# A change to a kernel

A Trainium2 kernel in Tile. Each change is traced through the code before it is run; then its result is given, and at the end why.

## The reference

~~~python
import numpy as np
def setup_inputs():
    batch = 256
    channels = 256
    length = 4096
    return {
        "x": np.random.randn(batch, channels, length).astype(np.float32),
        "eps": np.float32(1e-5),
    }
def reference(x: np.ndarray, eps: np.float32) -> np.ndarray:
    mean = np.mean(x, axis=2, keepdims=True)
    var = np.var(x, axis=2, keepdims=True)
    return ((x - mean) / np.sqrt(var + eps)).astype(np.float32)
import numpy as _np_drawn
_drawn = setup_inputs
def setup_inputs():
    _np_drawn.random.seed(60284312)
    return _drawn()
~~~

## The kernel

This version passes the check below.

~~~python
from contextlib import ExitStack
import concourse.bass as bass
import concourse.tile as tile
from concourse import bass_utils, mybir
from concourse._compat import with_exitstack
@with_exitstack
def kernel_body(
    ctx: ExitStack,
    tc: tile.TileContext,
    x: bass.AP,
    eps: bass.AP,
    out: bass.AP,
):
    nc = tc.nc
    fp32 = mybir.dt.float32
    AX = mybir.AxisListType
    AF = mybir.ActivationFunctionType
    ALU = mybir.AluOpType
    P = 128
    K = 4
    BUFS = 3
    Q = 3072
    x_flat = x.flatten_outer_dims()
    out_flat = out.flatten_outer_dims()
    n, d = x_flat.shape
    assert n % (P * K) == 0 and d & (d - 1) == 0
    ntiles = n // (P * K)
    x_t = x_flat.rearrange("(t p k) d -> t p k d", p=P, k=K)
    out_t = out_flat.rearrange("(t p k) d -> t p k d", p=P, k=K)
    assert ntiles == 128
    half = K // 2
    pool = ctx.enter_context(tc.tile_pool(name="pool", bufs=1))
    psum = ctx.enter_context(tc.tile_pool(name="psum", bufs=1, space=bass.MemoryType.PSUM))
    eps_tile = pool.tile([P, 1], fp32)
    junk = psum.tile([P, d], fp32)
    X = [pool.tile([P, K, d], fp32, name=f"x{s}") for s in range(BUFS)]
    mean, ss, std, rstd, nbias = (
        [pool.tile([P, K], fp32, name=f"{name}{s}") for s in range(BUFS)]
        for name in ("mean", "ss", "std", "rstd", "nbias")
    )
    loaded = [nc.alloc_semaphore(f"loaded{s}") for s in range(BUFS + 1)]
    stored = [nc.alloc_semaphore(f"stored{s}") for s in range(BUFS + 1)]
    own_v = nc.alloc_semaphore("own_v")
    own_a = nc.alloc_semaphore("own_a")
    means = nc.alloc_semaphore("means")
    stds = nc.alloc_semaphore("stds")
    scaled = nc.alloc_semaphore("scaled")
    done = [nc.alloc_semaphore(f"done{s}") for s in range(BUFS + 1)]
    ready = nc.alloc_semaphore("ready")
    probed = nc.alloc_semaphore("probed")
    def take(engine, sem, count):
        engine.wait_ge(sem, count)
        engine.sem_clear(sem)
    V, A, S = nc.vector, nc.scalar, nc.sync
    def vector_tile(s, r0=0, k=K, ld=None, dn=None):
        x = X[s]
        ld = loaded[s] if ld is None else ld
        dn = done[s] if dn is None else dn
        own = 0
        def mine(instruction):
            nonlocal own
            own += 1
            return instruction.then_inc(own_v, 1)
        if ld:
            take(V, ld, 16)
        for r in range(r0, r0 + k):
            V.tensor_scalar(
                out=x[:, r, :], in0=x[:, r, :], scalar1=1.0 / d, scalar2=None, op0=ALU.mult, op1=ALU.add,
                accum_out=mean[s][:, r : r + 1],
            ).then_inc(means, 1)
        for b in range(r0, r0 + k, 2):
            c = slice(b, b + 2)
            final = b == r0 + k - 2
            if final:
                take(V, stds, (b - r0) // 2 + 1)
            else:
                V.wait_ge(stds, (b - r0) // 2 + 1)
            mine(V.reciprocal(out=rstd[s][:, c], in_=std[s][:, c]))
            V.wait_ge(own_v, own)
            mine(V.scalar_tensor_tensor(
                out=nbias[s][:, c], in0=mean[s][:, c], scalar=-1.0 / d, in1=rstd[s][:, c], op0=ALU.mult, op1=ALU.mult
            ))
            if final:
                take(V, own_v, own)
            else:
                V.wait_ge(own_v, own)
            if final:
                V.sem_inc(scaled, 1)
            for r in range(b, b + 2):
                c = slice(r, r + 1)
                f = slice(Q, d) if r == r0 + k - 1 else slice(0, d)
                V.tensor_scalar(
                    out=x[:, r, f], in0=x[:, r, f], scalar1=rstd[s][:, c], scalar2=nbias[s][:, c],
                    op0=ALU.mult, op1=ALU.add,
                ).then_inc(dn, 1)
    def scalar_tile(s, r0=0, k=K, ld=None, dn=None):
        x = X[s]
        dn = done[s] if dn is None else dn
        last = r0 + k - 1
        own = 0
        def mine(instruction):
            nonlocal own
            own += 1
            return instruction.then_inc(own_a, 1)
        for r in range(r0, last + 1):
            c = slice(r, r + 1)
            if own:
                A.wait_ge(own_a, own)
            if r == last:
                take(A, means, k)
            else:
                A.wait_ge(means, r - r0 + 1)
            mine(A.activation(
                out=junk, in_=x[:, r, :], func=AF.Square, bias=mean[s][:, c], scale=-float(d), accum_out=ss[s][:, c]
            ))
            if (r - r0) % 2:
                c = slice(r - 1, r + 1)
                if r == last:
                    take(A, own_a, own)
                else:
                    A.wait_ge(own_a, own)
                A.activation(
                    out=std[s][:, c], in_=ss[s][:, c], func=AF.Sqrt, bias=eps_tile, scale=1.0 / d**3
                ).then_inc(stds, 1)
        c = slice(last, last + 1)
        take(A, scaled, 1)
        A.activation(
            out=x[:, last, :Q], in_=x[:, last, :Q], func=AF.Identity, bias=nbias[s][:, c], scale=rstd[s][:, c]
        ).then_inc(dn, 1)
    def rows_of(ap, t):
        if isinstance(t, int):
            return ap[t]
        first, period, count, i = t
        ap = ap[first : first + period * (count - 1) + 1 : period]
        return ap[bass.ds(i, 1)].rearrange("o p k d -> p (o k) d")
    def store(s, t):
        take(S, done[s], K + 1)
        S.dma_start(out=rows_of(out_t, t), in_=X[s][:, :, :]).then_inc(stored[s], 16)
    def load(s, t, wait=True):
        if wait:
            take(S, stored[s], 16)
        S.dma_start(out=X[s][:, :, :], in_=rows_of(x_t, t)).then_inc(loaded[s], 16)
    def half_of(h):
        return slice(h * half, (h + 1) * half)
    def second(sems, s, h):
        return sems[BUFS] if h else sems[s]
    def store_half(s, t, h):
        r = half_of(h)
        take(S, second(done, s, h), half + 1)
        S.dma_start(out=out_t[t][:, r, :], in_=X[s][:, r, :]).then_inc(second(stored, s, h), 16)
    def halves(tile_fn, s, first):
        for h in range(2):
            ld = second(loaded, s, h) if first or h == 0 else False
            tile_fn(s, h * half, half, ld, second(done, s, h))
    last = ntiles - 1
    rounds = (ntiles - 5) // BUFS
    L0 = 2
    with tc.tile_critical():
        for h in range(2):
            r = half_of(h)
            S.dma_start(out=X[0][:, r, :], in_=x_t[0][:, r, :]).then_inc(second(loaded, 0, h), 16)
        load(1, 1, wait=False)
        store_half(0, 0, 0)
        store_half(0, 0, 1)
        load(2, 2, wait=False)
        store(1, 1)
        take(S, stored[BUFS], 16)
        load(0, 3)
        with S.Fori(0, rounds) as i:
            for t in range(L0, L0 + BUFS):
                store(t % BUFS, (t, BUFS, rounds, i))
                load((t + 2) % BUFS, (t + 2, BUFS, rounds, i))
        load(last % BUFS, last)
        store((last - 2) % BUFS, last - 2)
        store((last - 1) % BUFS, last - 1)
        store_half(last % BUFS, last, 0)
        store_half(last % BUFS, last, 1)
        take(S, stored[(last - 2) % BUFS], 16)
        for p in range(1, 16):
            e = slice(0, 128 + 8 * p)
            S.dma_start(out=out_t[last - 2][:p, 0, e], in_=X[(last - 2) % BUFS][:p, 0, e]).then_inc(probed, 16)
            take(S, probed, 16)
        for s in ((last - 1) % BUFS, last % BUFS, BUFS):
            take(S, stored[s], 16)
        V.memset(eps_tile, eps / d**2).then_inc(ready, 1)
        halves(vector_tile, 0, True)
        vector_tile(1)
        with V.Fori(0, rounds) as i:
            for j in range(BUFS):
                vector_tile((L0 + j) % BUFS)
        vector_tile((last - 2) % BUFS)
        vector_tile((last - 1) % BUFS)
        halves(vector_tile, last % BUFS, False)
        take(A, ready, 1)
        halves(scalar_tile, 0, True)
        scalar_tile(1)
        with A.Fori(0, rounds) as i:
            for j in range(BUFS):
                scalar_tile((L0 + j) % BUFS)
        scalar_tile((last - 2) % BUFS)
        scalar_tile((last - 1) % BUFS)
        halves(scalar_tile, last % BUFS, False)
_INS = ['x', 'eps']
_OUTS = [((256, 256, 4096), 'float32')]
_NUMBERS = {'eps': 9.999999747378752e-06}
def kernel(**inputs):
    import numpy as _np
    import concourse.bacc as _bacc
    import concourse.tile as _tile
    from concourse import mybir as _mybir
    from concourse.bass_utils import run_bass_kernel_spmd as _run
    nc = _bacc.Bacc("TRN2", target_bir_lowering=False, num_devices=1)
    arrays, args = {}, []
    for name in _INS:
        if name in _NUMBERS:
            args.append(_NUMBERS[name])
            continue
        a = _np.ascontiguousarray(inputs[name])
        if a.dtype.kind in "iu":
            a = a.astype(_np.int64)
        arrays[f"in_{name}_dram"] = a
        args.append(nc.dram_tensor(f"in_{name}_dram", a.shape, _mybir.dt.from_np(a.dtype), kind="ExternalInput").ap())
    for i, (shape, dtype) in enumerate(_OUTS):
        dt = _mybir.dt.from_np(_np.dtype(dtype))
        args.append(nc.dram_tensor(f"out_{i}_dram", shape, dt, kind="ExternalOutput").ap())
    with _tile.TileContext(nc) as tc:
        kernel_body(tc, *args)
    r = _run(nc, [arrays], core_ids=[0])
    got = tuple(r.results[0][f"out_{i}_dram"] for i in range(len(_OUTS)))
    return got[0]
~~~

## The check

Each version is built for the chip and then run in the instruction-level simulator with its race detector on. The run must end, and the outputs must be finite and agree with the reference within bounds. A version can fail by a data race, a semaphore race, a deadlock, NaN or inf, wrong values, a read of memory that it has not written, or a refusal by the build. The simulator fills memory that was never written with NaN and refuses most reads of bytes that still belong to an earlier tile. Tile gives a tile its slot at its first write; tiles of one tag take their slots in the order in which the code first writes them, while other ready work may be reordered; a deadlock over slots is found when the kernel is built.

## Change 1, to the kernel above

~~~diff
--- before.py
+++ after.py
@@ -179,7 +179,7 @@
         for p in range(1, 16):
             e = slice(0, 128 + 8 * p)
             S.dma_start(out=out_t[last - 2][:p, 0, e], in_=X[(last - 2) % BUFS][:p, 0, e]).then_inc(probed, 16)
-            take(S, probed, 16)
+        take(S, probed, 15 * 16)
         for s in ((last - 1) % BUFS, last % BUFS, BUFS):
             take(S, stored[s], 16)
         V.memset(eps_tile, eps / d**2).then_inc(ready, 1)
~~~

### Trace

1. The diff has one hunk, in the tail of the `S` queue.
   - `take(S, probed, 16)` leaves the loop body of `for p in range(1, 16)`, and `take(S, probed, 15 * 16)` now follows the loop.
   - It touches semaphore `probed`, SBUF buffer `X[(last - 2) % BUFS]` as a source, and DRAM `out_t[last - 2]` as a destination. No shape, slot or PSUM bank changes.

2. Indices. `ntiles` = 65536 / 512 = 128, so `last` = 127 and `last - 2` = 125, with slot 125 % 3 = 2. `rounds` = 123 // 3 = 41. The loop stores tiles 2 to 124 and loads tiles 4 to 126. After it, `load(last % BUFS, last)` puts tile 127 in slot 1. The tail stores tile 125 from slot 2, tile 126 from slot 0 and tile 127 from slot 1.

3. Does the first probe DMA overlap the full store of tile 125? The line `take(S, stored[(last - 2) % BUFS], 16)` waits for `stored[2]` to reach 16 before p = 1 is issued. The store inside the loop for tile 122 also used `stored[2]`, but that value was consumed by the `take` in the load of tile 125. The full 16 therefore belongs to the store of tile 125, whose data has landed. This pair is ordered.

4. Can the source change under the probes? Slot 2 holds tile 125. The store's `take(S, done[s], K + 1)` consumed five increments: rows 0 to 3 from `V` (row 3 only from column 3072) and columns up to 3072 of row 3 from `A`. No later load targets slot 2, and the last tiles of `V` and `A` use slots 0 and 1. The probes only read the slot, and reads against reads are harmless.

5. Can the single wait be met early, or never? The 15 DMAs each add 16, giving 240, and the wait is for 240. Nothing else increments `probed`. A value of 240 needs every increment from all 15 DMAs, so no partial mixture meets it. The clear in `take` comes after all increments and no later one exists. The count is reachable, so there is no hang and no ambiguous wait. The earlier version reached 16 and cleared each time; the new form has no intermediate wait that could be met by the wrong DMA.

6. Are the destinations disjoint? Each writes `out_t[last - 2][:p, 0, e]` with `e = slice(0, 128 + 8 * p)`.
   - p = 1: partition 0, columns 0 to 135.
   - p = 2: partitions 0 to 1, columns 0 to 143.
   - p = 8: partitions 0 to 7, columns 0 to 191.
   - p = 15: partitions 0 to 14, columns 0 to 247.

   Every rectangle contains the one before it. All 15 write the 136 floats of partition 0, row 0, so each pair of DMAs overlaps in DRAM.

7. What orders p = 1 against p = 2 after the change? Before, `take(S, probed, 16)` stood between them and waited for the full increment. Now `S` issues them back to back with no wait between. Both sit on the SP queue, but issue order there is not completion order. The Trainium skill, in its DMA page, says that two DMAs through the same engine are not ordered: a later one may complete while an earlier one has not finished writing, and nothing orders DMAs across the 16 engines. The number of engines also varies here: by the rule for k, p = 2 can use two engines and p = 15 can use fifteen. The final wait for 240 comes after all of them and orders none against another.

8. Would values be wrong? Each probe copies the same finished bytes from slot 2 that the full store already wrote, so any landing order leaves the same result. The values stay right and finite, and the fault is only the unordered write against write.

9. The remaining tail: the loop over `(last - 1) % BUFS`, `last % BUFS` and `BUFS` takes `stored[0]`, `stored[1]` and `stored[3]`. Tile 126, the first half of 127 and the second half increment them once each. Those stores go to other tiles of `out`, apart from tile 125. `V` and `A` streams are untouched.

10. Weighing: semaphore counts, reads and values hold. The one fault is the overlapping DRAM writes of p = 1 to 15 in flight together, present on every schedule since no wait stands between them. The forecast is a data race reported at the second probe DMA against the first. The remaining doubt is whether the detector orders DMAs of one queue.

Verdict before the run: it fails with a data race (chance of passing: 13 in 100).

### Result

The version failed with a data race.

~~~text
RaceCondition: Single-core race (core 0)
WRITE(out_0_dram) without proper synchronization with prior op WRITE(out_0_dram) that updates probed to 16, but this WRITE only waited on probed >= 0. Both are SDMA packets (numbered per (queue, engine) ring, over the whole run, in the order their producers registered them): prior is packets on HWDGE queue of SP (qSPDynamicHW) engines 0 (#259 on engine 0); current is packets on HWDGE queue of SP (qSPDynamicHW) engines 0,1 (#260 on engine 0): same ring (engine 0), but no packet from #259 up to (not including) #260 carries DMB or WB, and a bit on the later packet itself orders nothing before it. [cut]
Prior Instruction I-143 :  SP DMACopy out=[dt.float32@out_0_dram_set+262144000:[[136, 1], [1, 136]]] in=[dt.float32@x2_65_set:[[16384, 1], [1, 136]]] queue=qSPDynamicHW mode=Copy oob_is_err=True cce_op=AluOpType.bypass single_packet=False ant_dge_precooked=True  update:S[probed]+=16
Current Instruction I-144 :  SP DMACopy out=[dt.float32@out_0_dram_set+262144000:[[16384, 2], [1, 144]]] in=[dt.float32@x2_65_set:[[16384, 2], [1, 144]]] queue=qSPDynamicHW mode=Copy oob_is_err=True cce_op=AluOpType.bypass single_packet=False ant_dge_precooked=True  update:S[probed]+=16
~~~

## Trying a fix

Steps 6, 7 and 10 found this fault. I-143 is the probe with p = 1 (136 columns), I-144 the one with p = 2 (two partitions, 144 columns). Both start at `out_0_dram_set+262144000`, and I-144 waited only on `probed >= 0`. With only the single wait for 240 after the loop, the destinations must be disjoint.

~~~diff
--- before.py
+++ after.py
@@ -178,5 +178,5 @@
         take(S, stored[(last - 2) % BUFS], 16)
         for p in range(1, 16):
-            e = slice(0, 128 + 8 * p)
+            e = slice(256 * p, 256 * p + 128 + 8 * p)
             S.dma_start(out=out_t[last - 2][:p, 0, e], in_=X[(last - 2) % BUFS][:p, 0, e]).then_inc(probed, 16)
         take(S, probed, 15 * 16)
~~~

Each probe keeps its shape but starts at column 256 * p. Widths run from 136 to 248, below 256, so no two destinations meet; p = 15 ends at 4088, within 4096. Source and destination share `e`, so the values stay right. The full store is already awaited, and 240 still counts every increment. The remaining risk is the detector's treatment of fifteen DMAs in flight on one semaphore, which looks small. Chance of passing: 93 in 100.

The patched version passed the check.

The run confirms that the patched version passes in the simulator; it was not run on a chip. The patch cures the fault: the fifteen destinations are disjoint, and all fifteen DMAs still share the one wait for 240. It adds no ordering. It gives up the nested column ranges, so the probes now copy other columns of row 0. The code shows no second place to mend.

## Why change 1 failed

The DMA skill page gives the rule: a shared queue does not order two writes; a full completion count waited on between them does. Before the change, `take(S, probed, 16)` inside the loop supplied it.

On a chip the writes are unordered too. However, every probe copies unchanged `X[(last - 2) % BUFS]` bytes to the places where the finished store already put them. Any landing order leaves the same output, so likely only the checker objects (not run).

The trace in hindsight. The forecast was right, down to the pair of DMAs that it named. Steps 6 and 7 decided it, and both hold. The doubt in step 10, whether the detector orders DMAs of one queue, is settled: it does not for this pair, even on the same ring. Step 8, that values stay right, follows from the code but is not shown by a run of the failing version, as the race was reported first. The patched version passed with the single wait of step 5, which bears out its count.

To carry over. When per-DMA waits inside a loop are merged into one wait after it, check whether any DMA now in flight writes bytes, in DRAM or in SBUF, that another of them writes or reads. A shared issuing queue, or a final wait for the full total, does not order such a pair. The one exception is within one ring, that is one queue of one DMA engine: there a later packet's write comes after an earlier packet's read.
